# A change to a kernel

A Trainium2 kernel in Tile. Each change is traced through the code before it is run; then its result is given, and at the end why.

## The inputs

From the reference program:

~~~python
D_MODEL = 1024
BATCH = 1
SEQ = 512
DEPTH = 2
HEAD_DIM = 64
CONV_CH = 256
CONV_WIDTH = 3
HGRN_HEADS = 4
HGRN_DK = 64
HGRN_DV = 64
HGRN_QK = HGRN_HEADS * HGRN_DK
HGRN_WIDTH = HGRN_HEADS * HGRN_DV
CHUNK = 64
FOX_HEADS = 8
FOX_WIDTH = FOX_HEADS * HEAD_DIM
Q_BLOCK = 128
MIX_WIDTH = CONV_CH + HGRN_WIDTH + FOX_WIDTH
MIX_IN_SIZES = (CONV_CH, CONV_CH, CONV_CH,
                HGRN_QK, HGRN_QK, HGRN_WIDTH, HGRN_WIDTH,
                FOX_WIDTH, FOX_WIDTH, FOX_WIDTH, FOX_HEADS)
MIX_IN = sum(MIX_IN_SIZES)
D_FF = 2816
EPS = 1e-6
MASK_VALUE = -1e30
kernel_name = "hybrid_parallel_conv_hgrn2_fox_macaron"
_drawn_inputs = setup_inputs
def setup_inputs(seed: int = 0) -> dict:
    key = jax.random.key(seed)
    ks = jax.random.split(key, 17)
    nrm = jax.random.normal
    f32 = jnp.float32
    return {
        "x": nrm(ks[0], (BATCH, SEQ, D_MODEL), f32),
        "ffn1_norm": 1.0 + 0.02 * nrm(ks[1], (DEPTH, D_MODEL), f32),
        "ffn1_w_in": nrm(ks[2], (DEPTH, D_MODEL, 2 * D_FF), f32) * D_MODEL ** -0.5,
        "ffn1_w_out": nrm(ks[3], (DEPTH, D_FF, D_MODEL), f32) * D_FF ** -0.5,
        "mix_norm": 1.0 + 0.02 * nrm(ks[4], (DEPTH, D_MODEL), f32),
        "w_mix_in": nrm(ks[5], (DEPTH, D_MODEL, MIX_IN), f32) * D_MODEL ** -0.5,
        "conv_w": nrm(ks[6], (DEPTH, CONV_WIDTH, CONV_CH), f32) * CONV_WIDTH ** -0.5,
        "hgrn_lb_logits": nrm(ks[7], (DEPTH, HGRN_QK), f32),
        "hgrn_out_gain": 1.0 + 0.02 * nrm(ks[8], (DEPTH, HGRN_DV), f32),
        "fox_q_gain": 1.0 + 0.02 * nrm(ks[9], (DEPTH, HEAD_DIM), f32),
        "fox_k_gain": 1.0 + 0.02 * nrm(ks[10], (DEPTH, HEAD_DIM), f32),
        "fox_f_bias": 2.0 + 0.5 * nrm(ks[11], (DEPTH, FOX_HEADS), f32),
        "w_mix_out": nrm(ks[12], (DEPTH, MIX_WIDTH, D_MODEL), f32) * MIX_WIDTH ** -0.5,
        "ffn2_norm": 1.0 + 0.02 * nrm(ks[13], (DEPTH, D_MODEL), f32),
        "ffn2_w_in": nrm(ks[14], (DEPTH, D_MODEL, 2 * D_FF), f32) * D_MODEL ** -0.5,
        "ffn2_w_out": nrm(ks[15], (DEPTH, D_FF, D_MODEL), f32) * D_FF ** -0.5,
    }
def setup_inputs(seed=0):
    import zlib
    import numpy as np
    out = dict(_drawn_inputs(seed))
    spreads = {}
    factors = {'ffn1_norm': 3.086,
     'hgrn_out_gain': 6.995,
     'fox_q_gain': 8.0,
     'fox_k_gain': 8.0,
     'ffn2_norm': 5.439}
    for name, (base, spread) in spreads.items():
        noise = np.random.default_rng([zlib.crc32(name.encode()), seed]).standard_normal(out[name].shape)
        drawn = base * np.exp(spread * noise) if base else spread * noise
        out[name] = __import__('jax').numpy.asarray(drawn.astype(out[name].dtype))
    for name, factor in factors.items():
        out[name] = (out[name] * factor).astype(out[name].dtype)
    return out
~~~

## The kernel

This version passes the check below. Parts that the changes do not touch are left out, as marked.

~~~python
from contextlib import ExitStack
import concourse.bass as bass
import concourse.tile as tile
from concourse import mybir
from concourse._compat import with_exitstack
from concourse.masks import make_identity
F32 = mybir.dt.float32
F32R = mybir.dt.float32r
BF16 = mybir.dt.bfloat16
U8 = mybir.dt.uint8
I32 = mybir.dt.int32
AF = mybir.ActivationFunctionType
ALU = mybir.AluOpType
AX = mybir.AxisListType
LNEXP = "natural_log_exp_and_others"
SILU = "silu_and_others"
NOSYNC = mybir.DependencyInfo(mybir.DependencyClass.NoSync, mybir.DependencyReason.DATA)
BANKS = {"mm": 3, "sc": 2, "pt": 2, "po": 1}
LOOK, LAG = 3, 1
P = 128
T = 512
D = 1024
DEPTH = 2
KD = D // P
FF = 2816
NFF = FF // P
CHUNKS = ((0, 8), (8, 8), (16, 6))
ORDER_IN = ("P1", "P2", "P6", "P5", "P7", "P3", "P4")
ORDER_OUT = ("P2", "P1", "P5", "P6", "P7", "P3", "P4")
LEAD = 3
AHEAD_LOAD, AHEAD_SUM = 4, 4
FIRST = 6
SKEW_HELD, SKEW_MOVING = 16, 48
EPS = 1e-6
CH = 64
NCH = T // CH
HD = 64
NH = 8
C_X, C_B, C_C, H_Q, H_F, H_I, H_G = (256 * i for i in range(7))
F_Q, F_K, F_V, F_F = 1792, 2304, 2816, 3328
NEGATIVE = ("P1", "P7", "P4")
SUM = {
    "P2": (1, 0), "P1": (0, 0), "P5": (0, 0), "P6": (0, 0), "P7": (0, 1), "P3": (1, 1), "P4": (0, 0),
}
def plan(covered):
# ... lines 46 to 54 left out
    at = {s: n for n, s in enumerate(seq)}
    N = len(seq)
    todo, lives, loose = {n: [] for n in range(-1, N)}, [], []
    def when(n, rank, *what):
        todo[max(n, -1)].append((rank, what))
    def between(a, b, *what):
        loose.append((max(a, 0), max(b, 0), what))
# ... lines 62 to 128 left out
class Trunk:
    def __init__(self, ctx, tc):
# ... lines 131 to 133 left out
        self.const = ctx.enter_context(tc.tile_pool(name="const", bufs=1))
        self.res = ctx.enter_context(tc.tile_pool(name="res", bufs=1))
        self.wp = ctx.enter_context(tc.tile_pool(name="wp", bufs=1))
        self.ps = ctx.enter_context(
            tc.tile_pool(name="ps", bufs=1, space=bass.MemoryType.PSUM)
        )
        self.ident = self.const.tile([P, P], F32, tag="ident", name="ident")
        make_identity(nc, self.ident)
        self.ones_mean = self.const.tile([P, P], F32, tag="ones_mean", name="ones_mean")
        nc.vector.memset(self.ones_mean, 1.0 / D)
        self.epsc = self.const.tile([P, 1], F32, tag="epsc", name="epsc")
        nc.vector.memset(self.epsc, EPS)
        self.xT = self.res.tile([P, KD, T], F32, tag="xT", name="xT")
# ... lines 147 to 151 left out
    def build_consts(self, scratch):
        nc = self.nc
        c = self.const
        self.ones_r = c.tile([1, 1], F32, tag="ones_r", name="ones_r")
        nc.vector.memset(self.ones_r, 1.0)
        self.ones_blk = c.tile([P, P], F32, tag="ones_blk", name="ones_blk")
# ... lines 158 to 160 left out
        self.heads2 = c.tile([P, 2], F32, tag="heads2", name="heads2")
        nc.vector.memset(self.heads2, 0.0)
        for h in range(2):
            nc.vector.memset(self.heads2[64 * h : 64 * h + 64, h : h + 1], 1.0)
        self.smask = c.tile([P, T], F32, tag="smask", name="smask")
        nc.vector.memset(self.smask, 1.0)
        nc.vector.memset(self.smask.rearrange("p (c t) -> p c t", t=CH)[:, :, 0:1], 0.0)
        self.identb = c.tile([P, P], BF16, tag="identb", name="identb")
        nc.vector.tensor_copy(self.identb, self.ident)
        self.utri = c.tile([P, T], F32R, tag="utri", name="utri")
        self.maskb = c.tile([P, P], BF16, tag="maskb", name="maskb")
        self.lmask = c.tile([P, 6, P], U8, tag="lmask", name="lmask")
        ft = scratch(I32)[:, :P]
        pt = scratch(I32)[:, :P]
        nc.gpsimd.iota(ft, pattern=[[1, P]], base=0, channel_multiplier=0)
        nc.gpsimd.iota(pt, pattern=[[0, P]], base=0, channel_multiplier=1)
        ftf = scratch(F32)[:, :P]
        ptf = scratch(F32)[:, :P]
        nc.vector.tensor_copy(ftf, ft)
        nc.vector.tensor_copy(ptf, pt)
        x = scratch(I32)[:, :P]
        nc.vector.tensor_tensor(x, ft, pt, op=ALU.bitwise_xor)
        xf = scratch(F32)[:, :P]
        nc.vector.tensor_copy(xf, x)
        later = scratch(F32)[:, :P]
        nc.vector.tensor_tensor(later, ftf, ptf, op=ALU.is_gt)
        a = scratch(F32)[:, :P]
        b = scratch(F32)[:, :P]
        for l in range(1, 7):
# ... lines 190 to 192 left out
            nc.vector.tensor_mul(self.lmask[:, l - 1, :], a, later)
        nc.vector.tensor_scalar(self.maskb, later, scalar1=-1e30, scalar2=None, op0=ALU.mult)
        nc.vector.tensor_tensor(self.utri[:, :P], ftf, ptf, op=ALU.is_ge)
        of = scratch(F32)[:, P:]
        nc.vector.memset(of, 1.0)
        nc.vector.tensor_copy(self.utri[:, P:], of)
    def n(self, s):
        self.uid += 1
        return f"{s}_{self.uid}"
    def bank(self, tag):
        return self.ps.tile([P, T], F32, tag=tag, name=self.n(tag), bufs=BANKS[tag])
    def next4(self):
        self.ntog += 1
        return [self.bank(t) for t in (("mm", "mm", "mm", "po"), ("sc", "sc", "pt", "pt"))[self.ntog % 2]]
    def table(self, name):
        p = self.nc.scalar.preload_act_table_set(name)
        for user in self.tab_users:
            self.tc.add_manual_dep(p.ins, user, NOSYNC, reason="table order")
        self.tab_users = []
        self.tab = p.ins.name
    def act(self, out, in_, func, **kw):
        i = self.nc.scalar.activation(out, in_, func, **kw)
        if self.tab is not None:
            self.tc.add_manual_dep(i.ins, self.tab, NOSYNC, reason="table order")
        self.tab_users.append(i.ins.name)
        return i
    def follow(self, engine, i):
        if engine in self.chain:
            self.tc.add_manual_dep(i.ins, self.chain[engine], NOSYNC, reason="given order")
        self.chain[engine] = i.ins.name
    def granule(self, parts, kk, ahead=True, skew=0, keep=False):
        nc = self.nc
        c = sum(ap.shape[1] for ap in parts)
        st = self.wp.tile([P, 1024], F32, tag="st", name=self.n("st"), bufs=2)
        s3 = st[:, : kk * c].rearrange("p (k c) -> p k c", k=kk)
        at = 0
# ... lines 229 to 236 left out
    def parted(self, src, pieces=1, skew=0, keep=False):
        nc = self.nc
        n = src.shape[1]
        hl = self.wp.tile([P, 2 * 1024 + 64], F32R, tag="hl", name=self.n("hl"), bufs=3)
        hh, ll = (hl[:, a + skew : a + skew + n] for a in (0, 1024))
# ... lines 242 to 249 left out
        return hh, ll
    def mm3(self, acc, ah, al, bh, bl, first, last, parted=False, keep=False):
        nc = self.nc
        n = bh.shape[-1]
# ... lines 254 to 264 left out
    def stream(self, *args, **kw):
        for _ in self.stream_steps(*args, **kw):
            pass
# ... lines 268 to 300 left out
    def xact(self, k):
        return self.xh[k], self.xl[k]
    def begin_norm(self, gain_ap):
        nc = self.nc
        self.gain = self.const.tile([P, KD], F32, tag="gain", name=self.n("gain"), bufs=2)
        nc.sync.dma_start(self.gain, gain_ap.rearrange("(k p) -> p k", p=P))
        self.sqacc = None
    def norm_part(self, j, pool, xj=None, part=None):
# ... lines 309 to 311 left out
        if part != 1:
            x2 = self.res.tile([P, 2, T], F32R, tag=f"x{j}", name=self.n("x2"))
# ... lines 314 to 323 left out
        if j == 0:
            self.sqacc = self.res.tile([P, T], F32, tag="sqa", name=self.n("sqa"))
            nc.scalar.activation(self.sqacc, xj, AF.Square)
        else:
            sq = pool.tile([P, T], F32, tag=self.tt, name=self.n("sq"), bufs=self.tb)
            nc.scalar.activation(sq, xj, AF.Square)
            nc.vector.tensor_add(self.sqacc, self.sqacc, sq)
    def rsqrt(self, out, v, r, t, keep=False):
        nc = self.nc
        A, V = ((lambda i, e=e: self.follow(e, i)) if keep else (lambda i: i) for e in "av")
        A(self.act(t, r, AF.Square))
        V(nc.vector.scalar_tensor_tensor(out=t, in0=v, scalar=EPS, in1=t, op0=ALU.add, op1=ALU.mult))
        V(nc.vector.tensor_scalar(t, t, scalar1=-0.5, scalar2=1.5, op0=ALU.mult, op1=ALU.add))
        V(nc.vector.tensor_mul(out, r, t))
    def end_norm(self, bank, pool, keep=False):
        nc = self.nc
        nc.tensor.matmul(bank, self.ones_mean, self.sqacc, start=True, stop=True)
        r = pool.tile([P, T], F32, tag=self.tt, name=self.n("nr"), bufs=self.tb)
        t = pool.tile([P, T], F32, tag=self.tt, name=self.n("nt"), bufs=self.tb)
        self.table(LNEXP)
        A = (lambda i: self.follow("a", i)) if keep else (lambda i: i)
        A(self.act(r, bank, AF.Ln, bias=self.epsc))
        A(self.act(r, r, AF.Exp, scale=-0.5))
        self.inv = self.res.tile([P, T], F32, tag="inv", name=self.n("inv"))
        self.rsqrt(self.inv, bank, r, t, keep)
    def ffn(self, w_in, w_out, next_gain, covered, begin=None, out=None):
        nc = self.nc
        tc = self.tc
        with tc.tile_pool(name=self.n("ffn"), bufs=1) as fp:
# ... lines 353 to 376 left out
                def parts(k, kk, dg=dg):
                    r = slice((f0 + k) * P, (f0 + k + kk) * P)
                    return [w_out[r, dg * 512 : (dg + 1) * 512]]
# ... lines 380 to 405 left out
    def cover(self, fp, w_in, covered, begin, then):
# ... lines 407 to 409 left out
        for f in range(0, covered, 2):
            banks = self.next4()
            def parts(k, kk, f=f):
                r = slice(k * P, (k + kk) * P)
                return [w_in[r, f * P : (f + 2) * P], w_in[r, FF + f * P : FF + (f + 2) * P]]
            opening = f == 0
            def norm():
                self.end_norm(self.bank("pt" if self.ntog % 2 == 0 else "po"), fp)
                self.xparts = self.halves_of_x(fp)
                for _ in range(2 if begin is not None else 7):
                    next(self.xparts)
# ... lines 421 to 426 left out
            if opening and begin is not None:
                nt = iter(["xh4", "xl4", "xh5", "xl5", "xh6", "xl6", "r2", "r3", "r4", "r5"])
                self.build_consts(lambda dt: fp.tile([P, T], dt, tag=next(nt), name=self.n("c")))
                self.lower_bounds(logits, fp.tile([P, T], F32, tag="g1", name=self.n("lb"), bufs=2))
# ... lines 431 to 438 left out
            def finish(i, f=f, banks=banks):
                self.finish(fp, f, i, banks[2 * i], banks[2 * i + 1], f + 2 == covered)
# ... lines 441 to 444 left out
    def finish(self, fp, f, i, pg, pu, keep):
        self.values(fp, f, i, *self.clear(fp, pg, pu, keep), keep)
    def clear(self, fp, pg, pu, keep):
        nc = self.nc
        gi = fp.tile([P, T], F32, tag="g2", name=self.n("gi"), bufs=2)
        ui = fp.tile([P, T], F32, tag="u2", name=self.n("ui"), bufs=2)
        A, V = ((lambda i, e=e: self.follow(e, i)) if keep else (lambda i: i) for e in "av")
        V(nc.vector.tensor_mul(gi, pg, self.inv))
        V(nc.vector.tensor_mul(ui, pu, self.inv))
        A(self.act(gi, gi, AF.Silu))
        return gi, ui
    def values(self, fp, f, i, gi, ui, keep):
        V = (lambda i: self.follow("v", i)) if keep else (lambda i: i)
        a, k = divmod(f + i, 4)
        for b in range(2):
            V(self.hidden(self.quarter(fp, 0, a, b)[:, k, :], *(t[:, 256 * b : 256 * b + 256] for t in (gi, ui)), a != b))
    def enter(self, fp, w_in, then):
        nc = self.nc
        H = T // 2
        A, V = (lambda i, e=e: self.follow(e, i) for e in "av")
        def stream(f, banks, given):
            def parts(k, kk):
                r = slice(k * P, (k + kk) * P)
                return [w_in[r, f * P : (f + 2) * P], w_in[r, FF + f * P : FF + (f + 2) * P]]
            return self.stream_steps(
                [(bk, slice(c, c + P), None) for bk, c in zip(banks, (0, 256, 128, 384))],
                parts, self.xact, KD, given=given,
            )
        ba = self.next4()
        first = stream(0, ba, lambda k: k == KD - 2)
        for _ in range(4):
# ... lines 476 to 479 left out
        self.ngain = self.const.tile([P, KD], F32, tag="ngain", name=self.n("ngain"))
        A(nc.scalar.activation(self.ngain, self.gain, AF.Copy, scale=-1.0))
# ... lines 482 to 487 left out
        def quarter(a, b):
            X[a, b] = t = fp.tile([P, 4, H], F32, tag=f"r{2 + 2 * a + b}", name=self.n("xn"))
            for k in range(4):
                i = 4 * a + k
                V(nc.vector.scalar_tensor_tensor(
                    out=t[:, k, :], in0=self.xT[:, i, b * H : (b + 1) * H],
                    scalar=(self.gain if a == b else self.ngain)[:, i : i + 1],
                    in1=self.inv[:, b * H : (b + 1) * H], op0=ALU.mult, op1=ALU.mult,
                ))
        def high(name):
            c = ORDER_IN.index(name)
            src, other = X[SUM[name]], name in NEGATIVE
            hi, lo = (
                fp.tile([P, 4, H], F32R, tag=f"x{w}{c}", name=self.n("xc")) for w in "hl"
# ... lines 502 to 504 left out
            def low():
                V(nc.vector.scalar_tensor_tensor(
                    out=lo, in0=src, scalar=-1.0, in1=hi, op0=ALU.mult, op1=ALU.subtract
                ) if other else nc.vector.tensor_sub(lo, src, hi))
            lows[name] = low
        def add(x, y):
            V(nc.vector.tensor_add(X[x], X[x], X[y]))
        def both(name):
            high(name)
            lows[name]()
        def row():
            next(second)
            next(second, None)
        cleared = {}
        def clear(f, i):
            banks = bb if f else ba
            cleared[f, i] = self.clear(fp, banks[2 * i], banks[2 * i + 1], True)
        def values(f, i):
            self.values(fp, f, i, *cleared.pop((f, i)), True)
# ... lines 524 to 561 left out
    def quarter(self, fp, c, a, b):
        if (c, a, b) not in self.hq:
            self.hq[c, a, b] = fp.tile(
                [P, 4, T // 2], F32, tag=f"r{('0123', '4512')[c][2 * a + b]}", name=self.n("hq")
            )
        return self.hq[c, a, b]
    def hidden(self, out, g, u, other):
        if other:
            return self.nc.vector.scalar_tensor_tensor(
                out=out, in0=g, scalar=-1.0, in1=u, op0=ALU.mult, op1=ALU.mult
            )
        return self.nc.vector.tensor_mul(out, g, u)
    def halves_of_x(self, fp):
        nc = self.nc
        H = T // 2
        self.ngain = self.const.tile([P, KD], F32, tag="ngain", name=self.n("ngain"))
        nc.scalar.activation(self.ngain, self.gain, AF.Copy, scale=-1.0)
        X = {}
        for a, b in ((0, 0), (1, 0), (1, 1), (0, 1)):
            X[a, b] = t = fp.tile([P, 4, H], F32, tag=f"r{2 + 2 * a + b}", name=self.n("xn"))
# ... lines 582 to 591 left out
        def part(name):
            c = ORDER_IN.index(name)
            src = q(*SUM[name])
            hi, lo = (
                fp.tile([P, 4, H], F32R, tag=f"x{w}{c}", name=self.n("xc")) for w in "hl"
            )
            self.two(hi, lo, src, name in NEGATIVE)
            self.xc[name] = hi, lo
# ... lines 600 to 609 left out
        yield part("P4")
    def two(self, hi, lo, src, other):
        nc = self.nc
        if other:
            return (
                nc.scalar.activation(hi, src, AF.Copy, scale=-1.0),
                nc.vector.scalar_tensor_tensor(
                    out=lo, in0=src, scalar=-1.0, in1=hi, op0=ALU.mult, op1=ALU.subtract
                ),
            )
        return nc.scalar.copy(hi, src), nc.vector.tensor_sub(lo, src, hi)
    def halved(self, fp, w_in, w_out, covered):
        nc = self.nc
        H = T // 2
        seq, steps = plan(covered)
        A, V, G, S = (lambda i, e=e: self.follow(e, i) for e in "avgs")
        raw, sums, parts, mov = {}, {}, {}, {}
        def src(u, q):
            kind, w = u
            if kind == "I":
                r, c, v = (q % 2) * 512, (q // 2) * FF + w * P, w_in
            else:
                r, c, v = (CHUNKS[w[0]][0] + 4 * (q % 2)) * P, (q // 2) * 512 + w[1] * 256, w_out
            return v[r : r + 512, c : c + 2 * P].rearrange("(k p) c -> p k c", p=P)
        def load(u, q, tag):
            raw[u, q] = t = self.res.tile([P, 4, 2 * P], F32, tag=f"x{tag}", name=self.n("w"))
            S(nc.sync.dma_start(t, src(u, q)))
        def add(u, q, q2):
            G(nc.gpsimd.dma_start(raw[u, q], src(u, q2), accum_op=ALU.add))
        def total(u, name):
            q = lambda i: raw[u, i]
            if name == "S2" and u[0] == "I":
                sums[u] = fp.tile([P, 4, 2 * P], F32, tag="S", name=self.n("S"), bufs=2)
            t, a, b, op = {
                "S1": lambda: (q(2), q(2), q(3), ALU.add),
                "S2": lambda: (sums.get(u, q(2)), q(2), q(0), ALU.add),
                "S3": lambda: (q(0), sums[u], q(3), ALU.subtract),
                "S4": lambda: (q(1), q(1), sums[u], ALU.add),
            }[name]()
            V(nc.vector.tensor_tensor(t, a, b, op=op))
        def prepare(kind, w, p):
# ... lines 651 to 657 left out
            hl = self.wp.tile([P, 2 * 1024 + 64], F32R, tag="hl", name=self.n("hl"), bufs=3)
# ... lines 659 to 662 left out
        def moving(c, p):
            hi, lo = (
                fp.tile([P, 4, H], F32R, tag=f"m{w}", name=self.n("m"), bufs=2) for w in "hl"
            )
            a, v = self.two(hi, lo, self.quarter(fp, c, *SUM[p]), p in NEGATIVE)
            A(a), V(v)
            mov[c, p] = hi, lo
        def total_hidden(c, x, y):
            x, y = (self.quarter(fp, c, *q) for q in (x, y))
            V(nc.vector.tensor_add(x, x, y))
        def add_second(u):
            G(nc.gpsimd.dma_start(raw[u, 1], sums[u], accum_op=ALU.add))
# ... lines 675 to 678 left out
        def product(u, p, bank, start, stop, parted):
            hi, lo = parts.pop((u, p))
            xh, xl = self.xc[p] if u[0] == "I" else mov[u[1][0], p]
            for i in range(2):
                acc, c = bank[:, i * H : (i + 1) * H], slice(i * P, (i + 1) * P)
                for k in range(4):
                    self.mm3(
                        acc, hi[:, k, c], lo[:, k, c], xh[:, k, :], xl[:, k, :],
                        start and i == 0 and k == 0, stop and i == 1 and k == 3,
                        parted and i == 0 and k == 0, True,
                    )
        tmp = lambda tag: fp.tile([P, T], F32, tag=tag, name=self.n(tag), bufs=2)
        pair = lambda t: t.rearrange("p (i t) -> p i t", i=2)
        tags = {0: (0, 3), 1: (5, 1), 2: (4, 2)}
        self.hh, self.hl = [], []
        names = (("mm", "mm", "mm", "po"), ("sc", "sc", "pt", "pt"))
        def run(n):
            for name, args in steps[n]:
                do[name](*args)
        u = seq[0][:2]
        for q in (2, 0, 3, 1):
            raw[u, q] = t = fp.tile(
# ... lines 701 to 718 left out
        def bank(kind):
            used[kind] += 1
            return self.bank(names[ring[kind]][(used[kind] - 1) % 4])
        for n, (kind, w, p) in enumerate(seq):
# ... lines 723 to 764 left out
            else:
# ... lines 766 to 773 left out
                else:
                    q = (w - CHUNKS[c][0]) // 2
                    y = fp.tile([P, 2, T], F32, tag="S", name=self.n("y"), bufs=2)
                    V(nc.vector.tensor_mul(y[:, :, H:], pair(g2), pair(u2)))
                    V(nc.vector.tensor_mul(y[:, :, :H], pair(g1), pair(acc)))
                    hh, hl = (
                        fp.tile([P, 2, T], F32R, tag=f"r{t}", name=self.n("hh")) for t in tags[q]
# ... lines 781 to 792 left out
    def lower_bounds(self, logits, scratch):
        nc = self.nc
        used = 0
        def take(*shape):
            nonlocal used
            n = shape[0] * (shape[1] if len(shape) > 1 else 1)
            t = scratch[:, used : used + n]
            used += n
            return t.rearrange("p (l r) -> p l r", r=2) if len(shape) > 1 else t
# ... lines 802 to 818 left out
        self.lb = self.const.tile([P, DEPTH, 2], F32, tag="lb", name="lb")
        self.lb1 = self.const.tile([P, DEPTH, 2], F32, tag="lb1", name="lb1")
# ... lines 821 to 834 left out
        one = take(DEPTH, 2)
# ... lines 836 to 843 left out
    def mix(self, l, w, w_out, conv_w, out_gain, q_gain, k_gain, f_bias, next_gain):
        nc, tc = self.nc, self.tc
        FM2 = [slice(0, P), slice(P, 2 * P)]
        TOK = [slice(c, c + P) for c in (0, 128, 256, 384)]
        with tc.tile_pool(name=self.n("mix"), bufs=1) as mp:
            col = lambda name, n: mp.tile([P, n], F32, tag=name, name=self.n(name))
            pair = lambda p, tag, dt=F32: [
                p.tile([P, T], dt, tag=f"{tag}{i}", name=self.n(tag)) for i in range(2)
# ... lines 852 to 867 left out
            def cols(*spans):
                return lambda k, kk: [w[k * P : (k + kk) * P, a : a + n] for a, n in spans]
            def features_steps(spans, banks, mid=None):
                bs = [self.bank(t) for t in banks]
                yield from self.stream_steps(
                    [(b, c, None) for b, c in zip(bs, FM2)], cols(*spans), self.xact, KD, mid
                )
                return bs
            def features(*args):
                g = features_steps(*args)
                while True:
                    try:
                        next(g)
                    except StopIteration as e:
                        return e.value
            def tokens(a, banks=("mm", "mm")):
                bs = [self.bank(t) for t in banks]
                jobs = []
                for i in range(4):
                    acc = bs[i // 2][:, 256 * (i % 2) : 256 * (i % 2) + 256]
                    jobs.append((acc, slice(0, 256), TOK[i]) + ((False,) if i % 2 else ()))
                yield from self.stream_steps(jobs, cols((a, 256)), self.xact, KD)
                return bs
            with tc.tile_pool(name=self.n("hg"), bufs=1) as hp:
# ... lines 892 to 905 left out
                for i in range(4):
                    nc.tensor.matmul(
                        ib[:, i : i + 1], inv[0:1, TOK[i]], self.ones_r[0:1, 0:1],
                        start=True, stop=True,
                    )
                self.invc, self.inv2 = col("invc", 4), col("inv2", 4)
# ... lines 912 to 917 left out
                q2 = [mp.tile([P, 2, T], F32, tag=f"hy{i}", name=self.n("q2")) for i in range(2)]
                for i in range(2):
                    nc.vector.tensor_mul(q[i], bq[i], inv)
                    for hh in range(2):
                        r = slice(64 * hh, 64 * hh + 64)
                        nc.gpsimd.memset(q2[i][r, 1 - hh, :], 0.0)
                        nc.sync.dma_start(q2[i][r, hh, :], q[i][r, :])
                bv = [self.bank(t) for t in ("mm", "sc", "sc", "mm")]
                self.stream(
                    [(bv[i][:, :264], slice(0, 264), TOK[i]) for i in range(4)],
                    cols((H_I, 256), (F_F, 8)), self.xact, KD,
                )
                v = hp.tile([P, 4, 256], F32, tag="v", name=self.n("v"))
                zf = mp.tile([P, 4, NH], F32, tag="zf", name=self.n("zf"))
                for i in range(4):
                    nc.scalar.activation(
                        v[:, i, :], bv[i][:, :256], AF.Copy, scale=self.invc[:, i : i + 1]
                    )
                    nc.vector.scalar_tensor_tensor(
# ... lines 937 to 939 left out
                run = [self.hgrn(l, pr, hp, z[pr], q[pr], q2[pr], v, sg[pr], og) for pr in range(2)]
                half = [{}, {}]
                def projections():
                    for hf in range(2):
                        yield from self.fox_qkv(mp, hf, tokens, half)
                dense = projections()
                step = 0
                while run:
                    for g in list(run):
                        if next(g, "end") == "end":
                            run.remove(g)
                        step += 1
                        if step > 2:
# ... lines 953 to 956 left out
            with tc.tile_pool(name=self.n("at"), bufs=1) as ap_:
# ... lines 958 to 960 left out
                inv2 = ap_.tile([P, T], F32, tag="t", name=self.n("iv2"), bufs=self.tb)
                nc.scalar.activation(inv2, inv, AF.Square)
                def conv():
                    for i in range(2):
                        bx, bc = yield from features_steps(
                            [(C_X + i * P, P), (C_C + i * P, P)], ("mm", "mm")
                        )
                        self.conv_in(ap_, i, bx, bc, inv2, cw)
                    bb = yield from features_steps([(C_B, 256)], ("mm", "mm"))
                    for i in range(2):
                        self.conv_out(ap_, i, bb[i])
                def beside(attend, dense):
                    for n, _ in enumerate(attend):
                        if n >= 2:
                            next(dense, None)
                    for _ in dense:
                        pass
                self.begin_norm(next_gain)
                order = [2, 3, 4, 5, 0, 1, 6, 7]
                def rows(k0, a, n):
                    return lambda k, kk: [
                        w_out[order[k0 + k] * P : (order[k0 + k] + kk) * P, a : a + n]
                    ]
                def act(k0):
                    return lambda k: (self.yh[order[k0 + k]], self.yl[order[k0 + k]])
                def add(j, bank):
                    nc.vector.tensor_add(self.xT[:, j, :], bank, self.xT[:, j, :])
                def most():
                    for dg in range(4):
                        banks = [self.bank("mm") for _ in range(2)]
                        yield from self.stream_steps(
                            [(bk, c, None) for bk, c in zip(banks, FM2)],
                            rows(0, 256 * dg, 256), act(0), 6,
                        )
                        for i in range(2):
                            add(2 * dg + i, banks[i])
# ... lines 997 to 1009 left out
    def conv_in(self, pool, i, px, pc, inv2, cw):
        nc = self.nc
        u = pool.tile([P, T], F32, tag="t", name=self.n("cu"), bufs=self.tb)
        y = self.mp.tile([P, T], F32, tag=f"cyl{i}", name=self.n("cy"))
# ... lines 1014 to 1017 left out
        nc.scalar.activation(y, u, AF.Copy, scale=tap(2))
# ... lines 1019 to 1026 left out
    def conv_out(self, pool, i, pb):
        nc = self.nc
        y = self.cy[i]
        u = pool.tile([P, T], F32, tag="t", name=self.n("cu"), bufs=self.tb)
        nc.vector.tensor_mul(u, pb, self.inv)
        nc.vector.tensor_mul(u, y, u)
        self.yl[i] = self.mp.tile([P, T], F32R, tag=f"cyl{i}", name=self.n("cyl"))
        nc.scalar.copy(self.yh[i], u)
        nc.vector.tensor_sub(self.yl[i], u, self.yh[i])
    def hgrn(self, l, pr, hp, z, q, q2, v, sg, og):
        nc = self.nc
        tmp = lambda: hp.tile([P, T], F32, tag="t", name=self.n("t"), bufs=self.tb)
        own = lambda tag, shape: hp.tile(shape, F32, tag=f"{tag}{pr}", name=self.n(tag))
        lb, lb1 = self.lb[:, l, pr : pr + 1], self.lb1[:, l, pr : pr + 1]
        h, t, n = tmp(), tmp(), tmp()
        nc.vector.tensor_scalar(h, z, scalar1=0.0, scalar2=0.5, op0=ALU.min, op1=ALU.mult)
        nc.vector.tensor_sub(t, h, z)
        self.act(h, h, AF.Exp)
        self.act(n, t, AF.Exp)
        lk, b = own("lk", [P, 2, T]), own("b", [P, T])
        lf, k = lk[:, 0, :], lk[:, 1, :]
        nc.vector.scalar_tensor_tensor(out=lf, in0=n, scalar=lb, in1=h, op0=ALU.mult, op1=ALU.add)
        nc.vector.tensor_add(n, n, h)
# ... lines 1050 to 1076 left out
        qe = hp.tile([P, T], F32, tag=f"z{pr}", name=self.n("qe"))
# ... lines 1078 to 1080 left out
        U, dec, S = tmp(), tmp(), own("S", [P, HD, NCH])
        U3, dec3 = (a.rearrange("p (v c) -> p v c", c=NCH) for a in (U, dec))
        ub = [self.bank("pt") for _ in range(2)]
        for i in range(4):
            for par, hh in ((0, 0), (1, 1), (0, 1), (1, 0)):
                r = slice(CH * par, CH * par + CH)
                o = slice(64 * hh, 64 * hh + 64)
                nc.tensor.matmul(
                    ub[par][o, i * HD : (i + 1) * HD],
                    kt[r, i * P + 64 * hh : i * P + 64 * hh + 64],
                    v[r, i, pr * P + 64 * hh : pr * P + 64 * hh + 64], start=True, stop=True,
                )
        for par in range(2):
            nc.scalar.copy(
                U3[:, :, par::2], ub[par][:, :256].rearrange("p (i v) -> p v i", i=4)
            )
        nc.scalar.copy(dec3, dc.unsqueeze(1).to_broadcast([P, HD, NCH]))
        nc.vector.tensor_tensor_scan(
            S.rearrange("p v c -> p (v c)"), dec, U, 0.0, op0=ALU.mult, op1=ALU.add
        )
        yield
        A = own("A", [P, 2, 4, P])
        A8 = A.rearrange("p h i t -> p (h i) t")
        for lev in range(7):
            w = 2**lev // 2
            half = lambda a, i: a.rearrange("p (n two w) -> p n two w", two=2, w=w)[:, :, i, :]
            e = tmp()
            if lev < 2:
                if lev == 0:
                    nc.vector.tensor_mul(e, q, k)
                else:
                    self.act(half(e, 1), half(lf, 1), AF.Exp)
                    nc.vector.tensor_mul(half(e, 1), half(e, 1), half(q, 1))
                    nc.vector.tensor_mul(half(e, 0), half(e, 1), half(k, 0))
                sb = self.bank("sc")
                for i in range(4):
                    nc.tensor.matmul(
                        sb[:, i:8:4], e[:, i * P : (i + 1) * P], self.heads2, start=True, stop=True
                    )
                d = sb[:, :8].unsqueeze(2)
                if lev == 0:
                    nc.vector.tensor_mul(
                        A8, self.ident.unsqueeze(1).to_broadcast([P, 8, P]), d.to_broadcast([P, 8, P])
                    )
                else:
                    m = self.lmask[:, 0, 1::2].unsqueeze(1).to_broadcast([P, 8, P // 2])
                    nc.vector.copy_predicated(A8[:, :, 1::2], m, d.to_broadcast([P, 8, P // 2]))
                    S2 = own("lk", [P, NCH - 1, P])
                    for hh in range(2):
                        o = slice(64 * hh, 64 * hh + 64)
                        nc.gpsimd.memset(S2[o, :, 64 - 64 * hh : P - 64 * hh], 0.0)
                        nc.scalar.copy(
                            S2[o, :, o], S[o, :, : NCH - 1].rearrange("p v c -> p c v")
                        )
                yield
                continue
            n2 = T // (2 * w)
            ref = b.rearrange("p (n s) -> p n s", s=2 * w)[:, :, w - 1 : w].to_broadcast(
                [P, n2, w]
            )
            nc.vector.tensor_add(half(e, 0), half(kb, 0), ref)
            nc.vector.tensor_sub(half(e, 1), half(b, 1), ref)
            self.act(e, e, AF.Exp)
            e2 = tmp().rearrange("p (h t) -> p h t", h=2)
            nc.vector.tensor_mul(
                e2.rearrange("p h (n w) -> p h n w", w=w),
                half(e, 1).unsqueeze(1).to_broadcast([P, 2, n2, w]),
                q2.rearrange("p h (n two w) -> p h n two w", two=2, w=w)[:, :, :, 1, :],
            )
            sb = self.bank("sc")
            s2 = sb.rearrange("p (h t) -> p h t", h=2)
            for i in range(4):
                t = slice(64 * i, 64 * i + 64)
                nc.tensor.matmul(
                    s2[:, :, t], e[:, i * P : (i + 1) * P], e2[:, :, t], start=True, stop=True
                )
            nc.vector.copy_predicated(
                half(A.rearrange("p h i t -> p (h i t)"), 1).rearrange("p (g n) w -> p g n w", g=8),
                half(self.lmask[:, lev - 1, :], 1).unsqueeze(1).to_broadcast([P, 8, 64 // w, w]),
                sb.rearrange("p (g n w) -> p g n w", g=8, w=w),
            )
            yield
        ob = self.bank("po")
        for i in range(4):
            for hh in range(2):
                o = slice(64 * hh, 64 * hh + 64)
                nc.tensor.matmul(
                    ob[o, i * P : (i + 1) * P],
                    v[:, i, pr * P + 64 * hh : pr * P + 64 * hh + 64],
                    A[:, hh, i, :], start=i == 0, stop=False, skip_group_check=True,
                )
        for c in range(1, NCH):
            t = slice(c * CH, (c + 1) * CH)
            nc.tensor.matmul(
                ob[:, t], S2[:, c - 1, :], qe[:, t],
                start=False, stop=c == NCH - 1, skip_group_check=True,
            )
        o, sq, r, t = tmp(), tmp(), tmp(), tmp()
        nc.scalar.activation(sq, ob, AF.Square)
        nc.scalar.copy(o, ob)
        yield
        mb = self.bank("sc")
        nc.tensor.matmul(mb, self.ones_blk, sq, start=True, stop=True)
        self.act(r, mb, AF.Ln, bias=self.epsc)
        self.act(r, r, AF.Exp, scale=-0.5)
        self.rsqrt(r, mb, r, t)
        nc.vector.tensor_mul(o, o, r)
        nc.vector.scalar_tensor_tensor(out=o, in0=o, scalar=og, in1=sg, op0=ALU.mult, op1=ALU.mult)
        y = self.mp.tile([P, 2, T], F32R, tag=f"hy{pr}", name=self.n("hy"))
        self.yh[2 + pr], self.yl[2 + pr] = y[:, 0, :], y[:, 1, :]
        nc.scalar.copy(self.yh[2 + pr], o)
        nc.vector.tensor_sub(self.yl[2 + pr], o, self.yh[2 + pr])
    def fox_decay(self, mp, zf):
        nc = self.nc
        a = mp.tile([P, 4, NH], F32, tag="fa", name=self.n("fa"))
        lf = mp.tile([P, 4, NH], F32, tag="fl", name=self.n("fl"))
# ... lines 1197 to 1200 left out
        lh = mp.tile([P, 4, NH], F32R, tag="flh", name=self.n("flh"))
        ll = mp.tile([P, 4, NH], F32R, tag="fll", name=self.n("fll"))
# ... lines 1203 to 1211 left out
        self.negc = mp.tile([NH, 2, T], F32R, tag="negc", name=self.n("negc"))
# ... lines 1213 to 1217 left out
    def fox_qkv(self, mp, hf, tokens, half):
        nc = self.nc
        qk = mp.tile([P, 4, 4, 2, HD], F32, tag="qk", name=self.n("qk"), bufs=2)
        for w, a in enumerate((F_Q, F_K)):
            for bi, bank in enumerate((yield from tokens(a + 256 * hf, ("mm", "po" if w and not hf else "mm")))):
                src = bank.rearrange("p (i h d) -> p i h d", i=2, h=4)
                s8 = lambda tag: mp.tile([P, 2, 4], F32, tag=tag, name=self.n(tag), bufs=2)
# ... lines 1225 to 1235 left out
        V = mp.tile([P, 4, 4, 2, HD], F32R, tag="V", name=self.n("V"), bufs=2)
        for bi, bank in enumerate((yield from tokens(F_V + 256 * hf))):
# ... lines 1238 to 1245 left out
        half[hf] = qk, V
    def fox_prep(self, pool, h, qk, g):
        nc = self.nc
        tl = lambda p, tag: pool.tile([p, T], F32R, tag=tag, name=self.n(tag), bufs=2)
        QA, QB, KA, KB = tl(P, "QA"), tl(66, "QB"), tl(P, "KA"), tl(66, "KB")
# ... lines 1251 to 1270 left out
    def fox_attend(self, pool, hf, qkv, g):
        nc = self.nc
        qk, V = qkv
        tl = lambda tag, n: pool.tile([P, T], F32, tag=tag, name=self.n(tag), bufs=n)
        def scores(ops, i):
            QA, QB, KA, KB = ops
            c, n = slice(i * P, (i + 1) * P), (i + 1) * P
            sb = self.bank("sc")
            nc.tensor.matmul(sb[:, :n], QA[:, c], KA[:, :n], start=True, stop=False)
            nc.tensor.matmul(sb[:, :n], QB[:, c], KB[:, :n], start=False, stop=False)
            nc.tensor.matmul(sb[:, c], self.identb, self.maskb, start=False, stop=True)
            s1 = lambda tag: pool.tile([P, 1], F32, tag=tag, name=self.n(tag), bufs=3)
            nm, rs = s1("nm"), s1("rs")
            nc.vector.tensor_reduce(nm, sb[:, :n], axis=AX.X, op=ALU.max, negate=True)
            pb = tl("P", 3)
            self.act(pb[:, :n], sb[:, :n], AF.Exp, bias=nm, accum_out=rs)
            nc.vector.reciprocal(rs, rs)
            if i == 3:
                nc.scalar.activation(pb[:, :n], pb[:, :n], AF.Copy, scale=rs)
            else:
                nc.vector.tensor_scalar(pb[:, :n], pb[:, :n], scalar1=rs, scalar2=None, op0=ALU.mult)
            return pb
# ... lines 1293 to 1323 left out
        for n, (h, i) in enumerate(items):
# ... lines 1325 to 1330 left out
            if i % 2 == 0:
                PH, PL = (
                    pool.tile([P, 4, 2, P], F32R, tag=t_, name=self.n(t_), bufs=2)
# ... lines 1334 to 1348 left out
    def turn_x(self):
        nc = self.nc
        res, self.xo = [], []
        for h in range(2):
            for i in range(4):
# ... lines 1354 to 1359 left out
                o = self.res.tile([P, 2, T], F32, tag=f"x{4 * h + i}", name=self.n("xt"))
# ... lines 1361 to 1363 left out
        return res
    def open_x(self, x, gain, fp, k, loaded=False):
        if not loaded:
            if k == 0:
# ... lines 1368 to 1377 left out
    def open_rest(self, j, fp):
        self.nc.vector.tensor_copy(self.xT[:, j, :], self.xb[j])
        self.norm_part(j, fp, self.xb.pop(j), 1)
    def load_x(self, x, j, fp):
        nc = self.nc
        xs = fp.tile([P, T], F32, tag=f"x{'hl'[j % 2]}{j // 2}", name=self.n("xs"))
        xs = xs.rearrange("p (i d) -> p i d", i=4)
        nc.sync.dma_start(xs, x[0, :, j * P : (j + 1) * P].rearrange("(i p) d -> p i d", p=P))
        b = self.bank(("sc", "mm")[self.ntog % 2] if j % 4 < 3 else ("pt", "po")[self.ntog % 2])
        for i in range(4):
            nc.tensor.transpose(b[:, i * P : (i + 1) * P], xs[:, i, :], self.ident)
        return b
# ... lines 1390 to 1410 left out
_INS = [
# ... lines 1412 to 1415 left out
def kernel(**inputs):
# ... lines 1417 to 1421 left out
    for name in _INS:
        a = np.ascontiguousarray(inputs[name])
        arrays[f"in_{name}_dram"] = a
        args.append(
            nc.dram_tensor(
# ... lines 1427 to 1429 left out
    out = nc.dram_tensor("out_0_dram", (1, T, D), F32, kind="ExternalOutput").ap()
# ... lines 1431 to 1435 left out
~~~

## The check

Each version is built for the chip and then run in the instruction-level simulator with its race detector on. The run must end, and the outputs must be finite and agree with the reference within bounds. A version can fail by a data race, a semaphore race, a deadlock, NaN or inf, wrong values, a read of memory that it has not written, or a refusal by the build. The simulator fills memory that was never written with NaN and refuses most reads of bytes that still belong to an earlier tile. Tile gives a tile its slot at its first write; tiles of one tag take their slots in the order in which the code first writes them, while other ready work may be reordered; a deadlock over slots is found when the kernel is built.

## Change 1, to the kernel above

~~~diff
--- before.py
+++ after.py
@@ -158,10 +158,12 @@
         nc.vector.memset(self.ones_blk, 0.0)
         for h in range(2):
             nc.vector.memset(self.ones_blk[64 * h : 64 * h + 64, 64 * h : 64 * h + 64], 1.0 / 64)
-        self.heads2 = c.tile([P, 2], F32, tag="heads2", name="heads2")
-        nc.vector.memset(self.heads2, 0.0)
-        for h in range(2):
-            nc.vector.memset(self.heads2[64 * h : 64 * h + 64, h : h + 1], 1.0)
+        self.ones_c = c.tile([P, 1], F32, tag="ones_c", name="ones_c")
+        nc.vector.memset(self.ones_c, 1.0)
+        self.ident2 = c.tile([P, CH], F32, tag="ident2", name="ident2")
+        for par in range(2):
+            r = slice(CH * par, CH * par + CH)
+            nc.vector.tensor_copy(self.ident2[r, :], self.ident[r, r])
         self.smask = c.tile([P, T], F32, tag="smask", name="smask")
         nc.vector.memset(self.smask, 1.0)
         nc.vector.memset(self.smask.rearrange("p (c t) -> p c t", t=CH)[:, :, 0:1], 0.0)
@@ -169,7 +171,7 @@
         nc.vector.tensor_copy(self.identb, self.ident)
         self.utri = c.tile([P, T], F32R, tag="utri", name="utri")
         self.maskb = c.tile([P, P], BF16, tag="maskb", name="maskb")
-        self.lmask = c.tile([P, 6, P], U8, tag="lmask", name="lmask")
+        self.lmask = c.tile([P, 6, CH], U8, tag="lmask", name="lmask")
         ft = scratch(I32)[:, :P]
         pt = scratch(I32)[:, :P]
         nc.gpsimd.iota(ft, pattern=[[1, P]], base=0, channel_multiplier=0)
@@ -190,7 +192,9 @@
             nc.vector.tensor_scalar(a, xf, scalar1=float(2 ** (l - 1)), scalar2=None, op0=ALU.is_ge)
             nc.vector.tensor_scalar(b, xf, scalar1=float(2**l), scalar2=None, op0=ALU.is_lt)
             nc.vector.tensor_mul(a, a, b)
-            nc.vector.tensor_mul(self.lmask[:, l - 1, :], a, later)
+            for par in range(2):
+                r = slice(CH * par, CH * par + CH)
+                nc.vector.tensor_mul(self.lmask[r, l - 1, :], a[r, r], later[r, r])
         nc.vector.tensor_scalar(self.maskb, later, scalar1=-1e30, scalar2=None, op0=ALU.mult)
         nc.vector.tensor_tensor(self.utri[:, :P], ftf, ptf, op=ALU.is_ge)
         of = scratch(F32)[:, P:]
@@ -915,13 +919,8 @@
                     op0=ALU.mult, op1=ALU.mult,
                 )
                 bq = features([(H_Q, 256)], ("mm", "mm"))
-                q2 = [mp.tile([P, 2, T], F32, tag=f"hy{i}", name=self.n("q2")) for i in range(2)]
                 for i in range(2):
                     nc.vector.tensor_mul(q[i], bq[i], inv)
-                    for hh in range(2):
-                        r = slice(64 * hh, 64 * hh + 64)
-                        nc.gpsimd.memset(q2[i][r, 1 - hh, :], 0.0)
-                        nc.sync.dma_start(q2[i][r, hh, :], q[i][r, :])
                 bv = [self.bank(t) for t in ("mm", "sc", "sc", "mm")]
                 self.stream(
                     [(bv[i][:, :264], slice(0, 264), TOK[i]) for i in range(4)],
@@ -937,7 +936,7 @@
                         out=zf[:, i, :], in0=bv[i][:, 256:264], scalar=self.invc[:, i : i + 1],
                         in1=fb, op0=ALU.mult, op1=ALU.add,
                     )
-                run = [self.hgrn(l, pr, hp, z[pr], q[pr], q2[pr], v, sg[pr], og) for pr in range(2)]
+                run = [self.hgrn(l, pr, hp, z[pr], q[pr], v, sg[pr], og) for pr in range(2)]
                 half = [{}, {}]
                 def projections():
                     for hf in range(2):
@@ -1033,7 +1032,7 @@
         self.yl[i] = self.mp.tile([P, T], F32R, tag=f"cyl{i}", name=self.n("cyl"))
         nc.scalar.copy(self.yh[i], u)
         nc.vector.tensor_sub(self.yl[i], u, self.yh[i])
-    def hgrn(self, l, pr, hp, z, q, q2, v, sg, og):
+    def hgrn(self, l, pr, hp, z, q, v, sg, og):
         nc = self.nc
         tmp = lambda: hp.tile([P, T], F32, tag="t", name=self.n("t"), bufs=self.tb)
         own = lambda tag, shape: hp.tile(shape, F32, tag=f"{tag}{pr}", name=self.n(tag))
@@ -1099,8 +1098,20 @@
             S.rearrange("p v c -> p (v c)"), dec, U, 0.0, op0=ALU.mult, op1=ALU.add
         )
         yield
-        A = own("A", [P, 2, 4, P])
-        A8 = A.rearrange("p h i t -> p (h i) t")
+        A = own("A", [P, 2, 4, CH])
+        rows = [slice(CH * x, CH * x + CH) for x in range(2)]
+        tag = ("sc", "pt")[pr]
+        def scores(held, moving, n):
+            sb = [self.bank(tag) for _ in range(2)]
+            for i in range(4):
+                for hh, par in ((0, 0), (1, 1), (0, 1), (1, 0)):
+                    c = 2 * i + par
+                    nc.tensor.matmul(
+                        sb[hh][rows[par], i * n : (i + 1) * n],
+                        held[rows[hh], c * CH : (c + 1) * CH], moving(rows[hh], c),
+                        start=True, stop=True,
+                    )
+            return [x[:, : 4 * n] for x in sb]
         for lev in range(7):
             w = 2**lev // 2
             half = lambda a, i: a.rearrange("p (n two w) -> p n two w", two=2, w=w)[:, :, i, :]
@@ -1112,26 +1123,16 @@
                     self.act(half(e, 1), half(lf, 1), AF.Exp)
                     nc.vector.tensor_mul(half(e, 1), half(e, 1), half(q, 1))
                     nc.vector.tensor_mul(half(e, 0), half(e, 1), half(k, 0))
-                sb = self.bank("sc")
-                for i in range(4):
-                    nc.tensor.matmul(
-                        sb[:, i:8:4], e[:, i * P : (i + 1) * P], self.heads2, start=True, stop=True
-                    )
-                d = sb[:, :8].unsqueeze(2)
-                if lev == 0:
-                    nc.vector.tensor_mul(
-                        A8, self.ident.unsqueeze(1).to_broadcast([P, 8, P]), d.to_broadcast([P, 8, P])
-                    )
-                else:
-                    m = self.lmask[:, 0, 1::2].unsqueeze(1).to_broadcast([P, 8, P // 2])
-                    nc.vector.copy_predicated(A8[:, :, 1::2], m, d.to_broadcast([P, 8, P // 2]))
-                    S2 = own("lk", [P, NCH - 1, P])
-                    for hh in range(2):
-                        o = slice(64 * hh, 64 * hh + 64)
-                        nc.gpsimd.memset(S2[o, :, 64 - 64 * hh : P - 64 * hh], 0.0)
-                        nc.scalar.copy(
-                            S2[o, :, o], S[o, :, : NCH - 1].rearrange("p v c -> p c v")
+                for hh, d in enumerate(scores(e, lambda r, c: self.ones_c[r, :], 1)):
+                    n = CH >> lev
+                    d = d.unsqueeze(2).to_broadcast([P, 4, n])
+                    if lev == 0:
+                        nc.vector.tensor_mul(
+                            A[:, hh], self.ident2.unsqueeze(1).to_broadcast([P, 4, n]), d
                         )
+                    else:
+                        m = self.lmask[:, 0, 1::2].unsqueeze(1).to_broadcast([P, 4, n])
+                        nc.vector.copy_predicated(A[:, hh, :, 1::2], m, d)
                 yield
                 continue
             n2 = T // (2 * w)
@@ -1141,45 +1142,55 @@
             nc.vector.tensor_add(half(e, 0), half(kb, 0), ref)
             nc.vector.tensor_sub(half(e, 1), half(b, 1), ref)
             self.act(e, e, AF.Exp)
-            e2 = tmp().rearrange("p (h t) -> p h t", h=2)
+            e2 = tmp()[:, : T // 2]
             nc.vector.tensor_mul(
-                e2.rearrange("p h (n w) -> p h n w", w=w),
-                half(e, 1).unsqueeze(1).to_broadcast([P, 2, n2, w]),
-                q2.rearrange("p h (n two w) -> p h n two w", two=2, w=w)[:, :, :, 1, :],
-            )
-            sb = self.bank("sc")
-            s2 = sb.rearrange("p (h t) -> p h t", h=2)
+                e2.rearrange("p (n w) -> p n w", w=w), half(e, 1), half(q, 1)
+            )
+            sb = scores(e, lambda r, c: e2[r, 32 * c : 32 * c + 32], 32)
+            for hh in range(2):
+                nc.vector.copy_predicated(
+                    half(A[:, hh].rearrange("p i t -> p (i t)"), 1).rearrange(
+                        "p (g n) w -> p g n w", g=4
+                    ),
+                    half(self.lmask[:, lev - 1, :], 1).unsqueeze(1).to_broadcast(
+                        [P, 4, 32 // w, w]
+                    ),
+                    sb[hh].rearrange("p (g n w) -> p g n w", g=4, w=w),
+                )
+            yield
+        ob = [self.bank(tag) for _ in range(2)]
+        def states(crossed):
             for i in range(4):
-                t = slice(64 * i, 64 * i + 64)
+                for hh in range(2):
+                    par = hh ^ crossed
+                    c = 2 * i + par
+                    if c:
+                        nc.tensor.matmul(
+                            ob[par][rows[hh], i * CH : (i + 1) * CH], S[rows[hh], :, c - 1],
+                            qe[rows[hh], c * CH : (c + 1) * CH],
+                            start=bool(crossed) and i == hh, stop=not crossed and i == 3,
+                            skip_group_check=True,
+                        )
+        states(1)
+        yield
+        for i in range(4):
+            for par, hh in ((0, 0), (1, 1), (0, 1), (1, 0)):
                 nc.tensor.matmul(
-                    s2[:, :, t], e[:, i * P : (i + 1) * P], e2[:, :, t], start=True, stop=True
+                    ob[par][rows[hh], i * CH : (i + 1) * CH],
+                    v[rows[par], i, pr * P + 64 * hh : pr * P + 64 * hh + 64],
+                    A[rows[par], hh, i, :], start=i == 0 and par == hh,
+                    stop=i == 3 and par != hh, skip_group_check=True,
                 )
-            nc.vector.copy_predicated(
-                half(A.rearrange("p h i t -> p (h i t)"), 1).rearrange("p (g n) w -> p g n w", g=8),
-                half(self.lmask[:, lev - 1, :], 1).unsqueeze(1).to_broadcast([P, 8, 64 // w, w]),
-                sb.rearrange("p (g n w) -> p g n w", g=8, w=w),
-            )
-            yield
-        ob = self.bank("po")
-        for i in range(4):
-            for hh in range(2):
-                o = slice(64 * hh, 64 * hh + 64)
-                nc.tensor.matmul(
-                    ob[o, i * P : (i + 1) * P],
-                    v[:, i, pr * P + 64 * hh : pr * P + 64 * hh + 64],
-                    A[:, hh, i, :], start=i == 0, stop=False, skip_group_check=True,
+        states(0)
+        o, sq, r, t = tmp(), tmp(), tmp(), tmp()
+        chunks = lambda a, par: a.rearrange("p (i c t) -> p i c t", c=2, t=CH)[:, :, par, :]
+        for out, func in ((sq, AF.Square), (o, AF.Copy)):
+            for par in range(2):
+                nc.scalar.activation(
+                    chunks(out, par), ob[par][:, : T // 2].rearrange("p (i t) -> p i t", t=CH), func
                 )
-        for c in range(1, NCH):
-            t = slice(c * CH, (c + 1) * CH)
-            nc.tensor.matmul(
-                ob[:, t], S2[:, c - 1, :], qe[:, t],
-                start=False, stop=c == NCH - 1, skip_group_check=True,
-            )
-        o, sq, r, t = tmp(), tmp(), tmp(), tmp()
-        nc.scalar.activation(sq, ob, AF.Square)
-        nc.scalar.copy(o, ob)
         yield
-        mb = self.bank("sc")
+        mb = self.bank("po")
         nc.tensor.matmul(mb, self.ones_blk, sq, start=True, stop=True)
         self.act(r, mb, AF.Ln, bias=self.epsc)
         self.act(r, r, AF.Exp, scale=-0.5)
~~~

### Trace

1. Hunks in diff order.
- `build_consts`: `heads2` removed; new `ones_c` [128,1] and `ident2` [128,64], copied from `ident[r, r]`.
- `lmask` shrinks to [128,6,64], written per `par` from `a[r, r]`, `later[r, r]`.
- `mix`: `q2` (tags `hy0`, `hy1`), its GpSimd memsets and DMAs removed; `hgrn` loses the argument.
- `hgrn`: `A` becomes [128,2,4,64]; `scores` takes two PSUM tiles of tag `sc` (pr 0) or `pt` (pr 1), each with `bufs` 2.
- Levels 0 and 1: `ones_c` is the moving operand; `S2` (tag `lk`) removed.
- Levels 2 to 6: `e2` is [128,256], built from `q`; two `copy_predicated` per level.
- `ob` becomes two tiles of the same tag, filled by `states(1)`, a `yield`, the `v`·`A` matmuls and `states(0)`; four ScalarE evacuations; `mb` moves from `sc` to `po`.

2. Constants. `ident2[p, t]` is 1 where t = p mod 64. In a diagonal block the xor of `ft` and `pt` equals the xor of the local indices, so `lmask[p, l, t]` is the in-chunk mask. Both inputs of each `tensor_mul` start on partition 0 or both on 64. Both `par` halves write all 128 partitions before `hgrn` reads them.

3. `scores`: are row tiles kept apart? The row tile is `rows[hh]` and the bank is `sb[hh]`, so each bank sees one row tile. The output starts on partition 64·par, the column tile. Bank hh, partition par·64+s, column i·n+j holds head hh, chunk 2i+par. For i = 0..3 and n = 32 columns 0..127 are written on all partitions, and `x[:, : 4 * n]` reads exactly those. Nothing accumulates, so `start=True` everywhere loses nothing.

4. Level values. Level 0: `d` is the sum of q·k over the head's 64 features, and `A[:, hh]` = `ident2`·d writes all of [128,4,64]. Level 1: even token s holds exp(lf)·q of s+1 times k of s; the mask `lmask[:, 0, 1::2]` selects t = s+1; n = 32 matches `A[:, hh, :, 1::2]`. Level 2 (w = 2): `half(e, 1)` is [128,128,2], 256 elements, 32 per chunk, matching `e2[r, 32 * c : 32 * c + 32]`. Destination [128,4,16,2], mask and source agree. Level 6 (w = 32): [128,4,1,32] on all three. The layout is right.

5. `states(1)`, written-bits. par = hh^1.
- i=0, hh=0: c=1, `ob[1]` partitions 0..63, columns 0..63, `start` true.
- i=0, hh=1: c=0, skipped.
- i=1, hh=0: c=3, `ob[1]`, columns 64..127, no start; bits clear, overwrite.
- i=1, hh=1: c=2, `ob[0]` partitions 64..127, `start` true.
- i=3: c=7 and c=6, overwrite.
The Trainium skill, PSUM — Partial Sum Buffer, says a first matmul clears bits over the bank for the quadrants it writes only, so the two halves are independent. Row tiles here: `ob[1]` gets row tile 0, `ob[0]` row tile 64.

6. The `v`·`A` matmuls. Row tile `rows[par]` goes into `ob[par]`. `ob[0]` partitions 0..63 start at (0,0), i=0; later i overwrite on clear bits. `ob[1]` partitions 64..127 likewise at (1,1). (0,1), i=0 writes `ob[0][64:128, 0:64]`, bits cleared in step 5, so it overwrites, correct for chunk 0 with no state. The other crossed blocks accumulate onto the state term. `states(0)` adds onto set bits. The sums equal the old ones: `S[rows[hh], :, c - 1]` is [k, v] with step 8, read after the scan wrote `S`.

7. Row tiles within one `ob` bank. `ob[0]` is written from row tile 64 in `states(1)` (last: i=3, hh=1) and from row tile 0 from the first `v`·`A` matmul on. `ob[1]` is written from row tile 0, then 64. The same page warns that two TensorE writes from different row tiles of one tiling mode into one bank × quadrant raise the collision error and that software must synchronise them. Tile gives two TensorE instructions queue order only.
- First pair: `ob[0][64:128, 192:256]` from row tile 64, then (0,0) into `ob[0][0:64]` from row tile 0. Same bank, different quadrants.
- Same-quadrant pair: that last state matmul, then (0,1), i=0 into `ob[0][64:128, 0:64]` from row tile 0, three matmuls later in this generator. For `ob[1][0:64]`: state matmul i=3, hh=0 from row tile 0, then (1,0) from row tile 64. For i ≥ 1 the same bytes are accumulated.
What orders them? The `yield` is a Python switch between generators and emits no wait. The `v`·`A` matmuls wait on `A`, finished by VectorE at level 6, but no VectorE instruction there waits on `states(1)`, so that wait does not imply completion of the state matmuls. The Trainium skill, TensorE: Matmul & The Clock Gate, says matmuls start and end in program order, yet also that different row groups run concurrently with starts a few ns apart; program order does not keep them from overlapping. Matmuls from the other `hgrn` or `dense` may fall between; they carry no wait on these writes either. This is an unordered pair of accesses to one PSUM bank and quadrant.

8. Slots. For pr 0, `ob` holds both `sc` slots from `states(1)` to the four activations; pr 1 holds both `pt` slots likewise. The alternation means pr 1's `ub` (`pt`) is read out in its own segment, before any `scores`. Between the yields, `fox_qkv` uses `mm` and `po` in the printed lines. `mb` on `po` (one slot): in `fox_qkv` the w=1, hf=0 `tokens` bank holds `po` over several yields. If `mb` were first written in that span, its matmul would wait for a release that needs later matmuls. The pacing after `if step > 2:` and `stream_steps` are left out, so the position cannot be counted. The old `ob` also took `po`, two segments earlier than `mb` does now; the move puts the use later. No cycle follows from the printed lines.

9. Removed blocks. With `q2` gone, `y` is the first `hy{pr}` tile of the layer and waits on nothing it needs. With `S2` gone, `lk` is not reused. Each level still takes `e` and `e2` from tag `t`. The ScalarE evacuations read columns 0..255 of `ob[par]`, all written in steps 5 and 6, and write every chunk of `sq` and `o`. SBUF use shrinks.

10. Weighing. Shapes, masks, written-bits and values close in steps 2 to 6, and reads of unwritten memory do not appear. The `po` slot question in step 8 is only possible. The row-tile switch in step 7 exists in every build, as no printed line places a wait between `states(1)` and the `v`·`A` matmuls; only the `yield` separates them, and a chance wait from interleaved work could cover it. The forecast is a PSUM bank conflict on `ob[0]` or `ob[1]` in the first `hgrn` of layer 0.

Verdict before the run: it fails with a data race (chance of passing: 38 in 100).

### Result

The version failed with a data race.

~~~text
PsumBankConflict: PSUM bank conflict (core 0): PE WRITE(sc_617_5200) and the earlier PE WRITE(sc_617_5200) both use PSUM bank 1, partitions 64-95, and nothing orders them: the earlier instruction is PE instruction #3432 and engine PE is only synchronized with PE instructions through #3413. PSUM collision: two Tensor Engine matmuls from different row tiles (stationary operands at SBUF partitions 64 and 0, tiling mode 64x64) write the same PSUM bank quadrant (partitions 64-127 and 64-127) without ordering. The PE array runs different row tiles of one tiling mode concurrently; on trn2 this is NRT error 1004 (PSUM_COLLISION) at 4 or more fp32 columns per matmul and silently wrong sums at 1-2 columns.
Prior Instruction I-5208 :  PE Matmult out=[dt.float32@sc_617_5200_set+32960:[[512, 64], [1, 64]]] in=[dt.float32@qe_480_4150_set+33152:[[512, 64], [1, 64]], dt.float32@S_495_4232_set+32773:[[512, 64], [8, 64]]] start_tensor_calc=False stop_tensor_calc=False tile_size=(64, 64) tile_position=(64, 64) 
Current Instruction I-5278 :  PE Matmult out=[dt.float32@sc_617_5200_set+32768:[[512, 64], [1, 64]]] in=[dt.float32@A_507_4338_set+256:[[512, 64], [1, 64]], dt.float32@v_462_4089_set+64:[[1024, 64], [1, 64]]] start_tensor_calc=False stop_tensor_calc=False tile_size=(64, 64) tile_position=(0, 64) 
~~~

## Trying a fix

Step 7 found it: I-5208 (PE #3432) is `states(1)` at i=3, hh=1, tile position (64, 64); I-5278 is the (0,1), i=0 `v`·`A` matmul at (0, 64). PE is synchronized only through #3413. A repair must supply a completion wait for both `ob` banks.

~~~diff
--- before.py
+++ after.py
@@ -1173,4 +1173,8 @@
                         )
         states(1)
+        gate = own("gate", [P, 1])
+        for par in range(2):
+            r = rows[1 - par]
+            nc.vector.tensor_copy(gate[r, :], ob[par][r, T // 2 - 1 : T // 2])
         yield
         for i in range(4):
~~~

Each copy reads a column of the last state matmul in its bank, so VectorE waits for that matmul; Tile serializes different engines on one bank, so the later `v`·`A` writes wait for VectorE. Afterwards each bank keeps one row tile, `rows[par]`. Both columns read are written, and `gate` needs far less than `A` gave up. The remaining risks are the mid-group read and a later fault that the race hid; passing is likely. Chance of passing: 82 in 100.

The patched version passed the check.

The pass confirms that a wait between `states(1)` and the `v`·`A` loop is enough, but not that both copies are needed, since no run tested either alone; the patched version was not run on a chip. The try's sentence that a repair must supply a wait for both `ob` banks is too strict: a PSUM bank for each row tile, with the partial sums added after evacuation, would also remove the collision. The patch cures the fault and keeps the whole change. In return, the `v`·`A` matmuls now also wait for VectorE's two copies. By the printed lines the copies could also stand after the `yield`, before the loop; that was not run.

## Why change 1 failed

The rule comes from the message and from the Trainium skill, PSUM — Partial Sum Buffer: different row tiles of one tiling mode writing one bank × quadrant without ordering collide, with error 1004 at 4 or more columns. These matmuls write 64 columns, so a chip can raise that error whenever the two overlap (not run on a chip). Before the change, `v[:, i, ...]` and `S2[:, c - 1, :]` both spanned all 128 partitions, so `ob` had one row tile.

The trace in hindsight. The forecast was right, and step 7 decided it with its same-quadrant pair. One detail is false but did not matter: step 9 says that each level takes `e` and `e2` from tag `t`, yet levels 0 and 1 reach `continue` before `e2`, so only levels 2 to 6 take it. The result settles step 10's doubt that "a chance wait from interleaved work could cover it": none did. Step 8 rested on left-out lines, the pacing after `if step > 2:` and `stream_steps`. The failing version was built and ran, and the patched version keeps `mb` on `po` and passes, so no slot deadlock arose there.

To carry over. When matmuls are split into row tiles, list for each PSUM tile the start partition of every stationary operand that writes it, across all loops; a bank quadrant written from two row tiles of one tiling mode needs a wait or an explicit drain between them, or each row tile needs its own bank or quadrant, and a generator `yield` is not a wait.
